# Layer-norm bias product of the spatial-gating unit moved from weight-unit tiles to whole-row tiles, inside a software-pipelined Strassen–Winograd block kernel

A Trainium2 kernel in Tile, reviewed for correctness before it was run.

## The reference

~~~python
import jax, jax.numpy as jnp
from jax import lax
import numpy as np
D_MODEL = 1024
BATCH = 1
SEQ = 2048
DEPTH = 1
CONV_WIDTH = 3
CONV_DIM = D_MODEL
CONV_GROUPS = 8
SGU_DIM = D_MODEL
SGU_HEADS = 8
SGU_HEAD_DIM = SGU_DIM // SGU_HEADS
CHUNK = 128
N_BRANCHES = 2
D_FF = 4 * D_MODEL
IN_COLS = 3 * CONV_DIM + 2 * SGU_DIM + N_BRANCHES * D_MODEL
EPS = 1e-6
kernel_name = "hybrid_shortconv_chunked_sgu_block"
SPLIT_POINTS = [
    CONV_DIM,
    2 * CONV_DIM,
    3 * CONV_DIM,
    3 * CONV_DIM + SGU_DIM,
    3 * CONV_DIM + 2 * SGU_DIM,
    3 * CONV_DIM + 2 * SGU_DIM + D_MODEL,
]
def rms_norm(x, g):
    xf = x.astype(jnp.float32)
    y = xf * lax.rsqrt(jnp.mean(xf * xf, axis=-1, keepdims=True) + EPS)
    return (y * g.astype(jnp.float32)).astype(x.dtype)
def layer_norm(x, g, b):
    xf = x.astype(jnp.float32)
    mu = jnp.mean(xf, axis=-1, keepdims=True)
    xc = xf - mu
    var = jnp.mean(xc * xc, axis=-1, keepdims=True)
    y = xc * lax.rsqrt(var + EPS) * g.astype(jnp.float32) + b.astype(jnp.float32)
    return y.astype(x.dtype)
def causal_depthwise_conv(z, w):
    seq = z.shape[1]
    zp = jnp.pad(z, ((0, 0), (CONV_WIDTH - 1, 0), (0, 0)))
    y = w[0] * zp[:, 0:seq]
    for k in range(1, CONV_WIDTH):
        y = y + w[k] * zp[:, k:k + seq]
    return y
def chunked_spatial_gating(u, v, w_s, b_s, ln_g, ln_b):
    bsz, seq, _ = v.shape
    n_chunks = seq // CHUNK
    vn = layer_norm(v, ln_g, ln_b).reshape(bsz, n_chunks, CHUNK, SGU_HEADS, SGU_HEAD_DIM)
    causal_mask = jnp.tril(jnp.ones((CHUNK, CHUNK), dtype=w_s.dtype))
    mixed = jnp.einsum('hts,bnshd->bnthd', w_s * causal_mask, vn)
    mixed = mixed + jnp.transpose(b_s)[None, None, :, :, None]
    return u * mixed.reshape(bsz, seq, SGU_DIM)
def setup_inputs(seed: int = 0) -> dict:
    key = jax.random.key(seed)
    ks = jax.random.split(key, 14)
    f32 = jnp.float32
    x = jax.random.normal(ks[0], (BATCH, SEQ, D_MODEL), f32)
    norm_mix = 1.0 + 0.02 * jax.random.normal(ks[1], (DEPTH, D_MODEL), f32)
    w_in = jax.random.normal(ks[2], (DEPTH, D_MODEL, IN_COLS), f32) * D_MODEL ** -0.5
    conv_w = jax.random.normal(ks[3], (DEPTH, CONV_WIDTH, CONV_DIM), f32) * CONV_WIDTH ** -0.5
    sgu_w = jax.random.normal(ks[4], (DEPTH, SGU_HEADS, CHUNK, CHUNK), f32) * CHUNK ** -0.5
    sgu_b = 1.0 + 0.02 * jax.random.normal(ks[5], (DEPTH, SGU_HEADS, CHUNK), f32)
    sgu_ln_g = 1.0 + 0.02 * jax.random.normal(ks[6], (DEPTH, SGU_DIM), f32)
    sgu_ln_b = 0.02 * jax.random.normal(ks[7], (DEPTH, SGU_DIM), f32)
    w_out = jax.random.normal(ks[8], (DEPTH, D_MODEL, D_MODEL), f32) * D_MODEL ** -0.5
    norm_mlp = 1.0 + 0.02 * jax.random.normal(ks[9], (DEPTH, D_MODEL), f32)
    w_ff1 = jax.random.normal(ks[10], (DEPTH, D_MODEL, D_FF), f32) * D_MODEL ** -0.5
    w_ff2 = jax.random.normal(ks[11], (DEPTH, D_FF, D_MODEL), f32) * D_FF ** -0.5
    final_norm = 1.0 + 0.02 * jax.random.normal(ks[12], (D_MODEL,), f32)
    return {
        "x": x, "norm_mix": norm_mix, "w_in": w_in, "conv_w": conv_w,
        "sgu_w": sgu_w, "sgu_b": sgu_b, "sgu_ln_g": sgu_ln_g, "sgu_ln_b": sgu_ln_b,
        "w_out": w_out, "norm_mlp": norm_mlp, "w_ff1": w_ff1, "w_ff2": w_ff2,
        "final_norm": final_norm,
    }
def reference(x, norm_mix, w_in, conv_w, sgu_w, sgu_b, sgu_ln_g, sgu_ln_b,
              w_out, norm_mlp, w_ff1, w_ff2, final_norm):
    for l in range(DEPTH):
        h = rms_norm(x, norm_mix[l])
        proj = jnp.einsum('bsd,dc->bsc', h, w_in[l])
        c_gate, b_gate, a_in, u, v, g_a, g_b = jnp.split(proj, SPLIT_POINTS, axis=-1)
        y_a = b_gate * causal_depthwise_conv(c_gate * a_in, conv_w[l])
        y_b = chunked_spatial_gating(jax.nn.gelu(u), jax.nn.gelu(v), sgu_w[l], sgu_b[l],
                                     sgu_ln_g[l], sgu_ln_b[l])
        merged = jax.nn.sigmoid(g_a) * y_a + jax.nn.sigmoid(g_b) * y_b
        x = x + jnp.einsum('bsd,de->bse', merged, w_out[l])
        h = rms_norm(x, norm_mlp[l])
        hid = jnp.square(jax.nn.relu(jnp.einsum('bsd,df->bsf', h, w_ff1[l])))
        x = x + jnp.einsum('bsf,fd->bsd', hid, w_ff2[l])
    return rms_norm(x, final_norm)
_first_inputs = setup_inputs
def setup_inputs(seed=0):
    import zlib
    import numpy as np
    out = dict(_first_inputs(seed))
    spreads = {}
    factors = {'norm_mix': 2.697,
     'sgu_b': 35.988,
     'sgu_ln_g': 52.123,
     'sgu_ln_b': 54.375,
     'norm_mlp': 12.8,
     'final_norm': 8.237}
    for name, (base, spread) in spreads.items():
        noise = np.random.default_rng([zlib.crc32(name.encode()), seed]).standard_normal(out[name].shape)
        drawn = base * np.exp(spread * noise) if base else spread * noise
        out[name] = __import__('jax').numpy.asarray(drawn.astype(out[name].dtype))
    for name, factor in factors.items():
        out[name] = (out[name] * factor).astype(out[name].dtype)
    return out
_narrow_inputs = setup_inputs
def setup_inputs(seed=0):
    out = dict(_narrow_inputs(seed))
    wider = {'sgu_b': 3.86, 'sgu_ln_g': 4.08, 'sgu_ln_b': 4.08, 'final_norm': 3.21}
    for name, times in wider.items():
        mean = out[name].mean()
        out[name] = (mean + times * (out[name] - mean)).astype(out[name].dtype)
    return out
_drawn_inputs = setup_inputs
def setup_inputs(seed=0):
    import zlib
    import numpy as np
    out = dict(_drawn_inputs(seed))
    spreads = {}
    factors = {}
    for name, (base, spread) in spreads.items():
        noise = np.random.default_rng([zlib.crc32(name.encode()), seed]).standard_normal(out[name].shape)
        drawn = base * np.exp(spread * noise) if base else spread * noise
        out[name] = __import__('jax').numpy.asarray(drawn.astype(out[name].dtype))
    for name, factor in factors.items():
        out[name] = (out[name] * factor).astype(out[name].dtype)
    return out
~~~

## The kernel before

This version deadlocked:

~~~text
DeadlockException: Deadlock detected!
Tile wu_100_593 (needed by I-594, InstActivation from kernel.py::89) is waiting for a slot of tag 'wu' of pool 'wunit' (bufs=4); all of that tag's slots are held by wu_65_468, wu_81_522, wu_91_565, wu_97_586.
Tile rq_128_778 (needed by I-779, InstDMACopy from kernel.py::407) is waiting for a slot of tag 'rq' of pool 'rawq' (bufs=9); all of that tag's slots are held by rq_106_640, rq_112_675, rq_117_709, rq_123_744, rq_60_440, rq_64_466, rq_80_520, rq_90_563, rq_96_584.
If the tiles on a line above must be live at the same time, raise bufs= for their tag or give some of them another tag.
  line 833, in kernel: with _tile.TileContext(nc) as tc:
~~~

~~~python
from contextlib import ExitStack
import concourse.bass as bass
import concourse.tile as tile
from concourse import mybir
from concourse.masks import make_identity
from concourse._compat import with_exitstack
F32 = mybir.dt.float32
F32R = mybir.dt.float32r
BF16 = mybir.dt.bfloat16
AF = mybir.ActivationFunctionType
ALU = mybir.AluOpType
P = 128
D = 1024
KT = D // P
EPS = 1e-6
HB = 512
BLK = 2 * HB
CH = HB // P
WARM = 20
NF = 32
NPAIR = NF // 2
ORDER = "1674253"
GROUP = {"1": "b", "6": "b", "7": "b", "4": "b", "2": "d", "5": "c", "3": "c"}
QUARTER = {"2": (0, 0), "3": (0, 1), "4": (1, 0), "5": (1, 1)}
C_SEG, B_SEG, A_SEG, U_SEG, V_SEG, GA_SEG, GB_SEG = range(7)
G_MIX, G_MLP, G_CONV, G_LN = 0, 1, 2, 5
@with_exitstack
def hybrid_block_kernel(
    ctx: ExitStack,
    tc: tile.TileContext,
    x: bass.AP,
    norm_mix: bass.AP,
    w_in: bass.AP,
    conv_w: bass.AP,
    sgu_w: bass.AP,
    sgu_b: bass.AP,
    sgu_ln_g: bass.AP,
    sgu_ln_b: bass.AP,
    w_out: bass.AP,
    norm_mlp: bass.AP,
    w_ff1: bass.AP,
    w_ff2: bass.AP,
    final_norm: bass.AP,
    out: bass.AP,
):
    nc = tc.nc
    x, out = x[0], out[0]
    w_in, w_out, w_ff1, w_ff2 = w_in[0], w_out[0], w_ff1[0], w_ff2[0]
    S = x.shape[0]
    NBLK = S // BLK
    H = sgu_w.shape[1]
    lo, hi = slice(0, HB), slice(HB, D)
    def pool(name, bufs, **kw):
        return ctx.enter_context(tc.tile_pool(name=name, bufs=bufs, reuse_waits="tile", **kw))
    const = pool("const", 1)
    stat = pool("stat", 12)
    psum = ctx.enter_context(tc.tile_pool(name="psum", bufs=8, space=bass.MemoryType.PSUM))
    hold = pool("hold", 1)
    wunit = pool("wunit", 4)
    rawq = pool("rawq", 9)
    half = pool("half", 8)
    big = pool("big", 12)
    count = [0]
    def nm(s):
        count[0] += 1
        return f"{s}_{count[0]}"
    def slot(dt=F32):
        return big.tile([P, D], dt, tag="big", name=nm("big"))
    def hf(dt=F32):
        return half.tile([P, HB], dt, tag="hf", name=nm("hf"))
    def rq():
        return rawq.tile([P, HB], F32, tag="rq", name=nm("rq"))
    def wtile():
        return wunit.tile([P, 2, HB], F32R, tag="wu", name=nm("wu"))
    def bank():
        return psum.tile([P, HB], F32, tag="ps", name=nm("ps"))
    def small(n):
        return stat.tile([P, n], F32, tag=f"st{n}", name=nm("st"))
    def held(place, dt=F32R):
        shape = [P, 2, CH, HB] if dt == F32R else [P, CH, D]
        return hold.tile(shape, dt, tag=f"hold{place}", name=nm("hold"))
    def add(o, a, b):
        nc.vector.tensor_tensor(o, a, b, ALU.add)
    def sub(o, a, b):
        nc.vector.tensor_tensor(o, a, b, ALU.subtract)
    def mul(o, a, b):
        nc.vector.tensor_tensor(o, a, b, ALU.mult)
    def copy(o, a):
        nc.scalar.activation(o, a, AF.Copy)
    def split(h, l, src):
        copy(h, src)
        sub(l, src, h.bitcast(F32))
    def split_new(src):
        u = wtile()
        split(u[:, 0, :], u[:, 1, :], src)
        return u
    def passes(ps, stat_of, mov_of, first, last, goes_on=False):
        for n, (a, b) in enumerate(((0, 0), (0, 1), (1, 0))):
            nc.tensor.matmul(
                ps,
                lhsT=stat_of(a),
                rhs=mov_of(b),
                start=first and n == 0,
                stop=last and n == 2,
                skip_group_check=goes_on,
            )
    ident = const.tile([P, P], F32, name="ident")
    make_identity(nc, ident)
    mhalf = const.tile([P, 1], F32, name="mhalf")
    nc.gpsimd.memset(mhalf, -0.5)
    junk = const.tile([P, D], BF16, name="junk")
    vecs = const.tile([P, 6 * KT], F32, name="vecs")
    zt = const.tile([P, 2, 2 + BLK], F32, name="zt")
    tails = const.tile([P, KT, 2], F32, name="tails")
    def dram(name, shape):
        return tc.dram_tile(shape, F32, name=name)
    blocks = range(NBLK)
    x1d = [[dram(f"x1d{b}_{i}", [P, D]) for i in range(2 * CH)] for b in blocks]
    h1d = [{p: dram(f"h1d{b}_{p}", [P, CH, HB]) for p in ORDER + "x"} for b in blocks]
    h2d = [{p: dram(f"h2d{b}_{p}", [P, CH, HB]) for p in ORDER} for b in blocks]
    mixd = [[dram(f"mixd{b}_{h}", [P, BLK]) for h in range(H)] for b in blocks]
    md = [{p: dram(f"md{b}_{p}", [P, CH, HB]) for p in ORDER} for b in blocks]
    hidd = [{p: dram(f"hidd{b}_{p}", [P, NPAIR, HB]) for p in ORDER} for b in blocks]
    sgd = [dram(f"sgd{i}", [P, D]) for i in range(3)]
    def vec(row, k):
        return vecs[:, row * KT + k : row * KT + k + 1]
    def load_vecs():
        rows = const.tile([6 * KT, P], F32, name="vec_rows")
        for n, v in ((G_MIX, norm_mix[0]), (G_MLP, norm_mlp[0]), (G_LN, sgu_ln_g[0])):
            nc.sync.dma_start(
                out=rows[n * KT : (n + 1) * KT, :], in_=v.rearrange("(k p) -> k p", p=P)
            )
        nc.sync.dma_start(
            out=rows[G_CONV * KT : (G_CONV + 3) * KT, :],
            in_=conv_w[0].rearrange("w (k p) -> (w k) p", p=P),
        )
        ps = bank()
        nc.tensor.transpose(ps[:, : 6 * KT], rows, ident[: 6 * KT, : 6 * KT])
        nc.vector.tensor_copy(vecs, ps[:, : 6 * KT])
    def rstd_of(ssq):
        v = small(1)
        nc.vector.tensor_scalar(v, ssq, 1.0 / D, EPS, ALU.mult, ALU.add)
        r = small(1)
        nc.gpsimd.tensor_tensor(r, v, mhalf, ALU.pow)
        return r
    def rms_row(t):
        ssq = small(1)
        nc.scalar.activation(junk, t, AF.Square, accum_out=ssq)
        nc.vector.tensor_scalar(t, t, rstd_of(ssq), None, ALU.mult)
    def quarter_jobs(row_of, g_row, dst, first_too=False):
        st = {}
        def begin(i):
            t = slot()
            nc.sync.dma_start(out=t, in_=row_of(i))
            rms_row(t)
            st[i] = t
        def turned(i):
            t, a = st.pop(i), slot()
            for k0 in (0, CH):
                ps = bank()
                for k in range(CH):
                    nc.tensor.transpose(
                        ps[:, k * P : (k + 1) * P], t[:, (k0 + k) * P : (k0 + k + 1) * P], ident
                    )
                g = vecs[:, g_row * KT + k0 : g_row * KT + k0 + CH]
                nc.vector.tensor_tensor(
                    a[:, k0 * P : (k0 + CH) * P].rearrange("p (k t) -> p k t", k=CH),
                    ps.rearrange("p (k t) -> p k t", k=CH),
                    g.unsqueeze(2).to_broadcast([P, CH, P]),
                    ALU.mult,
                )
            st["a", i] = a
        def sums(r):
            a1, a2 = st.pop(("a", r)), st.pop(("a", r + CH))
            a11, a12, a21, a22 = a1[:, lo], a1[:, hi], a2[:, lo], a2[:, hi]
            def sink(p, a):
                nc.gpsimd.dma_start(out=dst[p][:, r, :], in_=a)
            sink("1", a11)
            s1, s2, s3, s4 = hf(), hf(), hf(), hf()
            add(s1, a21, a22)
            sub(s2, s1, a11)
            sink("6", s2)
            sub(s3, a11, a21)
            sink("7", s3)
            sink("4", a22)
            sink("2", a12)
            sink("5", s1)
            sub(s4, a12, s2)
            sink("3", s4)
            if first_too:
                sink("x", a21)
        out = []
        for r in range(CH):
            for i in (r, r + CH):
                out += [lambda i=i: begin(i), lambda i=i: turned(i)]
            out.append(lambda r=r: sums(r))
        return out
    def quarters(hq, src, p, place=None):
        parts = []
        def load():
            for r in range(CH):
                t = rq()
                nc.sync.dma_start(out=t, in_=src[p][:, r, :])
                parts.append(t)
        def prep():
            t = held(place or p)
            for r, part in enumerate(parts):
                tr = slice(r * P, (r + 1) * P)
                split(t[:, 0, :, tr], t[:, 1, :, tr], part.rearrange("p (k t) -> p k t", k=CH))
            hq[p] = t
        return load, prep
    def step(load, prep, run):
        return {"load": load, "prep": prep, "run": run, "before": []}
    def nothing():
        pass
    def bring(s, load, prep):
        f, g = s["load"], s["prep"]
        s["load"] = lambda: (load(), f())
        s["prep"] = lambda: (prep(), g())
    def drive(steps, loads_ahead, prep_ahead):
        nl, npre = 0, 0
        for s, st in enumerate(steps):
            while nl < min(len(steps), s + loads_ahead + 1):
                steps[nl]["load"]()
                nl += 1
            while npre < min(len(steps), s + prep_ahead + 1):
                steps[npre]["prep"]()
                npre += 1
            for f in st["before"]:
                f()
            st["run"]()
    def weight_sums(p, raw, st, keep):
        b11, b12, b21, b22 = raw
        if p == "6":
            sub(b11, b12, b11)
            sub(b12, b22, b12)
        if p == "6" or (p == "4" and not keep):
            t = hf()
            sub(t, b22, b11)
            st["t2"] = t
        if p == "4":
            sub(st["t2"], b21, st["t2"])
        return {
            "1": b11, "6": st.get("t2"), "7": b12, "4": st.get("t2"),
            "2": b21, "5": b11, "3": b22,
        }[p]
    def pair_steps(hq, cols, sink):
        raw, units, st = [], {}, {}
        def load():
            for n in range(2):
                for k in range(2):
                    t = rq()
                    src = cols[n][k * HB : (k + 1) * HB, :]
                    nc.sync.dma_start(
                        out=t.rearrange("p (k c) -> p k c", k=CH),
                        in_=src.rearrange("(k p) c -> p k c", p=P),
                    )
                    raw.append(t)
        def prep(p):
            b11, b21, b12, b22 = raw
            units[p] = split_new(weight_sums(p, (b11, b12, b21, b22), st, True))
        def run(p):
            first = p in "125"
            if first:
                st[GROUP[p]] = bank()
            ps = st[GROUP[p]]
            u, h = units.pop(p), hq[p]
            for k in range(CH):
                passes(
                    ps,
                    lambda a: u[:, a, k * P : (k + 1) * P],
                    lambda b: h[:, b, k, :],
                    first and k == 0,
                    k == CH - 1,
                    not first,
                )
            if p in "167":
                st["s" + p] = hf()
                copy(st["s" + p], ps)
            else:
                m, n = QUARTER[p]
                sink(m, n, ps, {"2": st["s1"], "3": st["s6"], "5": st["s7"], "4": None}[p])
        return {
            p: step(load if p == "1" else nothing, lambda p=p: prep(p), lambda p=p: run(p))
            for p in ORDER
        }
    def stagger(pairs):
        place = {}
        for i, pr in enumerate(pairs):
            for n, p in enumerate(ORDER):
                place[7 * i + 2 * n + 1] = pr[p]
        return [place[k] for k in sorted(place)]
    def plus(t, ps, addend):
        if addend is None:
            return ps
        add(t, ps, addend)
        return t
    sg = {}
    def load_sgu():
        wt = slot()
        w3 = wt.rearrange("p (h s) -> p h s", h=H)
        nc.sync.dma_start(out=w3, in_=sgu_w[0].rearrange("h t s -> t h s"))
        mask = rq()[:, :P]
        nc.gpsimd.memset(mask, 1.0)
        nc.gpsimd.affine_select(
            out=mask,
            in_=mask,
            pattern=[[-1, P]],
            compare_op=ALU.is_ge,
            fill=0.0,
            base=0,
            channel_multiplier=1,
        )
        for h in range(H):
            mul(w3[:, h, :], w3[:, h, :], mask)
        sg["w3"] = w3
    def turn_sgu():
        w3 = sg.pop("w3")
        sg["w"] = []
        for q in range(H // 4):
            t = slot(F32R)
            t4 = t.rearrange("p (h a t) -> p h a t", h=4, a=2)
            ps = bank()
            for i in range(4):
                nc.tensor.transpose(ps[:, i * P : (i + 1) * P], w3[:, 4 * q + i, :], ident)
            ps3 = ps.rearrange("p (h t) -> p h t", h=4)
            copy(t4[:, :, 0, :], ps3)
            sub(t4[:, :, 1, :], ps3, t4[:, :, 0, :].bitcast(F32))
            nc.gpsimd.dma_start(out=sgd[q], in_=t.bitcast(F32))
            sg["w"].append(t)
    def sgu_product(h, parts):
        ps = bank()
        for c in range(2):
            o = ps[:, c * 2 * P : (c + 1) * 2 * P]
            r = sg["w"][(h + c) // 4][:, (h + c) % 4 * 2 * P : ((h + c) % 4 + 1) * 2 * P]
            for n, part in enumerate(parts):
                nc.tensor.matmul(o, lhsT=part(h + c), rhs=r, start=n == 0, stop=n == 1)
        return ps.rearrange("p (c a t) -> p c a t", c=2, a=2)
    def sgu_bias():
        lnb, t = slot(), slot()
        nc.sync.dma_start(out=lnb, in_=sgu_ln_b[0].partition_broadcast(P))
        nc.sync.dma_start(out=t, in_=sgu_b[0].rearrange("h t -> (h t)").partition_broadcast(P))
        for q in range(2):
            u = split_new(lnb[:, q * HB : (q + 1) * HB])
            for h in (4 * q, 4 * q + 2):
                parts = [
                    lambda g, a=a: u[:, a, (g - 4 * q) * P : (g - 4 * q + 1) * P] for a in range(2)
                ]
                p4 = sgu_product(h, parts)
                th = t[:, h * P : (h + 2) * P].rearrange("p (c t) -> p c t", c=2)
                add(th, p4[:, :, 0, :], th)
                add(th, p4[:, :, 1, :], th)
        nc.gpsimd.dma_start(out=sgd[2], in_=t)
        sg["bias"] = t
    def reload_sgu():
        sg["w"] = []
        for q in range(2):
            t = slot(F32R)
            nc.sync.dma_start(out=t.bitcast(F32), in_=sgd[q])
            sg["w"].append(t)
        sg["bias"] = slot()
        nc.sync.dma_start(out=sg["bias"], in_=sgd[2])
    def ln_jobs(blk, m, gv, sums):
        st = {}
        def norm(i):
            t = gv[i]
            mu, nmu, ssq = small(1), small(1), small(1)
            add(mu, sums[:, 2 * i : 2 * i + 1], sums[:, 2 * i + 1 : 2 * i + 2])
            nc.vector.tensor_scalar(nmu, mu, -1.0 / D, None, ALU.mult)
            nc.vector.tensor_scalar(t, t, nmu, None, ALU.add)
            nc.scalar.activation(junk, t, AF.Square, accum_out=ssq)
            nc.vector.tensor_scalar(t, t, rstd_of(ssq), None, ALU.mult)
            vh, vl = slot(F32R), slot(F32R)
            split(vh, vl, t)
            gv[i] = None
            st[i] = (vh, vl)
        def mix(i, q):
            vh, vl = st[i]
            t = hf()
            t3 = t.rearrange("p (h t) -> p h t", h=4)
            for c in (0, 2):
                h = 4 * q + c
                parts = [lambda g, v=v: v[:, g * P : (g + 1) * P] for v in (vh, vl)]
                p4 = sgu_product(h, parts)
                for e in range(2):
                    g, o = vec(G_LN, h + e), t3[:, c + e, :]
                    b = sg["bias"][:, (h + e) * P : (h + e + 1) * P]
                    nc.vector.scalar_tensor_tensor(o, p4[:, e, 1, :], g, b, ALU.mult, ALU.add)
                    nc.vector.scalar_tensor_tensor(o, p4[:, e, 0, :], g, o, ALU.mult, ALU.add)
                    c0 = m * HB + i * P
                    nc.gpsimd.dma_start(out=mixd[blk][h + e][:, c0 : c0 + P], in_=o)
            if q == 1:
                st.pop(i)
        jobs = []
        for i in range(CH):
            jobs += [lambda i=i: norm(i), nothing, lambda i=i: mix(i, 0), lambda i=i: mix(i, 1)]
        return jobs
    def v_steps(blk, hq, done):
        steps = []
        for m in range(2):
            st = {}
            for h in range(2):
                for k in range(KT):
                    def load(k=k, h=h, r=[]):
                        t = rq()
                        c0 = V_SEG * D + h * HB
                        nc.sync.dma_start(out=t, in_=w_in[k * P : (k + 1) * P, c0 : c0 + HB])
                        return t
                    box = {}
                    def prep(box=box):
                        box["u"] = split_new(box.pop("raw"))
                    def run(m=m, h=h, k=k, box=box, st=st):
                        if h == 0 and k == 0:
                            st["gv"], st["sums"] = [None] * CH, small(2 * CH)
                        if k == 0:
                            st["banks"] = [bank() for _ in range(CH)]
                        u = box.pop("u")
                        a_of = hq[("12", "x4")[m][k // CH]]
                        for i in range(CH):
                            passes(
                                st["banks"][i],
                                lambda a: a_of[:, a, k % CH, i * P : (i + 1) * P],
                                lambda b: u[:, b, :],
                                k == 0,
                                k == KT - 1,
                            )
                        if k < KT - 1:
                            return
                        for i in range(CH):
                            if h == 0:
                                st["gv"][i] = slot()
                            nc.scalar.activation(
                                st["gv"][i][:, h * HB : (h + 1) * HB],
                                st["banks"][i],
                                AF.Gelu_apprx_tanh,
                                accum_out=st["sums"][:, 2 * i + h : 2 * i + h + 1],
                            )
                        if h == 1:
                            done(m, st["gv"], st["sums"])
                    steps.append(
                        step(lambda f=load, box=box: box.update(raw=f()), prep, run)
                    )
        return steps
    def in_steps(blk, hq):
        pairs = []
        for j in range(CH):
            st = {}
            def tok(m):
                return slice(m * HB, (m + 1) * HB)
            def ztok(m):
                return slice(2 + m * HB, 2 + (m + 1) * HB)
            def start(j=j, st=st):
                st["cs"] = [slot() for _ in range(2)]
                for n in range(2):
                    if blk == 0:
                        nc.gpsimd.memset(zt[:, n, 0:2], 0.0)
                    else:
                        nc.gpsimd.tensor_copy(zt[:, n, 0:2], tails[:, j + CH * n, :])
            def c_sink(m, n, ps, a, st=st):
                o = st["cs"][n][:, tok(m)]
                if a is None:
                    copy(o, ps)
                else:
                    add(o, ps, a)
            def a_sink(m, n, ps, a, j=j, st=st):
                z, c = zt[:, n, ztok(m)], st["cs"][n][:, tok(m)]
                mul(z, plus(z, ps, a), c)
                if (m, n) == QUARTER[ORDER[-1]]:
                    st.pop("cs")
                    st["y"] = [slot() for _ in range(2)]
                    for e in range(2):
                        y, k = st["y"][e], j + CH * e
                        nc.scalar.activation(
                            y, zt[:, e, 0:BLK], AF.Copy, scale=vec(G_CONV, k)
                        )
                        for w in (1, 2):
                            nc.vector.scalar_tensor_tensor(
                                y, zt[:, e, w : w + BLK], vec(G_CONV + w, k), y, ALU.mult, ALU.add
                            )
                        if blk + 1 < NBLK:
                            nc.gpsimd.tensor_copy(tails[:, k, :], zt[:, e, BLK : BLK + 2])
            def b_sink(m, n, ps, a, st=st):
                y = st["y"][n][:, tok(m)]
                mul(y, y, plus(hf() if a is not None else None, ps, a))
            def gate(act, name, last, m, n, ps, a, j=j, st=st):
                t = hf()
                nc.scalar.activation(t, plus(t, ps, a), act)
                o = st[name][n][:, tok(m)]
                mul(o, o, t)
                if last and (m, n) == QUARTER[ORDER[-1]]:
                    finish(j, st)
            def load_mix(j=j, st=st):
                st["mix"] = [slot() for _ in range(2)]
                for n in range(2):
                    nc.gpsimd.dma_start(out=st["mix"][n], in_=mixd[blk][j + CH * n])
            def finish(j, st):
                y1, y2 = st.pop("y")
                m1, m2 = st.pop("mix")
                add(y1, y1, m1)
                add(y2, y2, m2)
                a11, a21, a12, a22 = y1[:, lo], y1[:, hi], y2[:, lo], y2[:, hi]
                s1, s2, s3, s4 = m1[:, lo], m1[:, hi], m2[:, lo], m2[:, hi]
                add(s1, a21, a22)
                sub(s3, a11, a21)
                sub(s2, s1, a11)
                sub(s4, a12, s2)
                for p, src in zip(ORDER, (a11, s2, s3, a22, a12, s1, s4)):
                    nc.gpsimd.dma_start(out=md[blk][p][:, j, :], in_=src)
            def u_gate(*a, last, j=j, st=st, gate=gate):
                gate(AF.Gelu_apprx_tanh, "mix", last, *a)
            def ga_gate(*a, last, gate=gate):
                gate(AF.Sigmoid, "y", last, *a)
            def gb_gate(*a, last, gate=gate):
                gate(AF.Sigmoid, "mix", last, *a)
            def with_last(f, last):
                return lambda m, n, ps, a: f(m, n, ps, a, last=last)
            if j % 2 == 0:
                order = [
                    (C_SEG, c_sink), (A_SEG, a_sink), (U_SEG, with_last(u_gate, False)),
                    (B_SEG, b_sink), (GA_SEG, with_last(ga_gate, False)),
                    (GB_SEG, with_last(gb_gate, True)),
                ]
            else:
                order = [
                    (C_SEG, c_sink), (A_SEG, a_sink), (GB_SEG, with_last(gb_gate, False)),
                    (B_SEG, b_sink), (GA_SEG, with_last(ga_gate, False)),
                    (U_SEG, with_last(u_gate, True)),
                ]
            for n, (seg, sink) in enumerate(order):
                cols = [
                    w_in[:, seg * D + (j + CH * e) * P : seg * D + (j + CH * e + 1) * P]
                    for e in range(2)
                ]
                pr = pair_steps(hq, cols, sink)
                if n == 0:
                    pr["4"]["before"].append(start)
                if n == 2:
                    pr["7"]["before"].append(load_mix)
                pairs.append(pr)
        return stagger(pairs)
    def row_steps(a_src, w, rows_of, nk, i0, x1, places, finish):
        wrows, hid, banks, units, hraw = ({}, {}), {}, {}, {}, {}
        np_ = (nk + CH - 1) // CH
        def load(p, n):
            if p in "16":
                e = "16".index(p)
                if n % CH == 0:
                    wrows[e][n // CH] = held(places[e][n // CH], F32)
                r0 = rows_of(i0 + n)[e]
                nc.sync.dma_start(out=wrows[e][n // CH][:, n % CH, :], in_=w[r0 : r0 + P, :])
            t = rq()
            nc.sync.dma_start(out=t, in_=a_src[p][:, i0 + n, :])
            hraw[p, n] = t
        def prep(p, n):
            if n % CH == 0:
                hid[p, n // CH] = held(places[2]())
            h = hid[p, n // CH]
            split(h[:, 0, n % CH, :], h[:, 1, n % CH, :], hraw.pop((p, n)))
            w1 = wrows[0][n // CH][:, n % CH, :]
            raw = (w1[:, lo], w1[:, hi], None, None)
            if p != "1":
                w2 = wrows[1][n // CH][:, n % CH, :]
                raw = raw[:2] + (w2[:, lo], w2[:, hi])
            units[p, n] = split_new(weight_sums(p, raw, {}, False))
        def run(p, n):
            first = p in "125"
            if first and n == 0:
                banks[GROUP[p]] = [bank() for _ in range(CH)]
            u = units.pop((p, n))
            h = hid[p, n // CH]
            for r in range(CH):
                passes(
                    banks[GROUP[p]][r],
                    lambda a: h[:, a, n % CH, r * P : (r + 1) * P],
                    lambda b: u[:, b, :],
                    first and n == 0,
                    n == nk - 1,
                    not first,
                )
            if n < nk - 1:
                return
            for r in range(CH):
                m, c = {"1": (0, 0), "6": (0, 1), "7": (1, 1)}.get(p) or QUARTER[p]
                t = x1[r + m * CH][:, c * HB : (c + 1) * HB]
                add(t, banks[GROUP[p]][r], t)
                if p not in "167":
                    finish(r + m * CH, c)
        return [
            step(
                lambda p=p, n=n: load(p, n),
                lambda p=p, n=n: prep(p, n),
                lambda p=p, n=n: run(p, n),
            )
            for p in ORDER
            for n in range(nk)
        ]
    def rows_in(x1, src):
        for i in range(2 * CH):
            x1[i] = slot()
            nc.sync.dma_start(out=x1[i], in_=src(i))
    def rotate(names):
        k = [0]
        def nxt():
            k[0] += 1
            return names[(k[0] - 1) % len(names)]
        return nxt
    def out_steps(blk, nxt):
        x1, halves = [None] * (2 * CH), set()
        def finish(i, h):
            if (i, 1 - h) in halves:
                nc.gpsimd.dma_start(out=x1d[blk][i], in_=x1[i])
                x1[i] = None
            halves.add((i, h))
        steps = row_steps(
            md[blk], w_out, lambda i: (i * P, (i + CH) * P), CH, 0, x1, ("1", "6", nxt), finish
        )
        r0 = blk * BLK
        steps[1]["before"].append(
            lambda: rows_in(x1, lambda i: x[r0 + i * P : r0 + (i + 1) * P, :])
        )
        return steps
    def ff1_steps(blk, hq):
        def one(i):
            st = {}
            def sink(m, n, ps, a):
                if not st:
                    st["m"] = [slot(), slot()]
                t = st["m"][n][:, m * HB : (m + 1) * HB]
                nc.scalar.activation(t, plus(t, ps, a), AF.Relu)
                nc.scalar.activation(t, t, AF.Square)
                if (m, n) != QUARTER[ORDER[-1]]:
                    return
                m1, m2 = st["m"]
                a11, a21, a12, a22 = m1[:, lo], m1[:, hi], m2[:, lo], m2[:, hi]
                s12, s34 = slot(), slot()
                s1, s2, s3, s4 = s12[:, lo], s12[:, hi], s34[:, lo], s34[:, hi]
                add(s1, a21, a22)
                sub(s3, a11, a21)
                sub(s2, s1, a11)
                sub(s4, a12, s2)
                for p, src in zip(ORDER, (a11, s2, s3, a22, a12, s1, s4)):
                    nc.gpsimd.dma_start(out=hidd[blk][p][:, i, :], in_=src)
            return sink
        return stagger(
            [
                pair_steps(
                    hq, [w_ff1[:, (2 * i + n) * P : (2 * i + n + 1) * P] for n in range(2)], one(i)
                )
                for i in range(NPAIR)
            ]
        )
    def ff2_steps(blk, nxt):
        x1, fs = [None] * (2 * CH), {}
        sums = {}
        def finish(i, h):
            if not sums:
                sums["t"] = small(2 * CH)
                sums["fin"] = slot()
                nc.sync.dma_start(out=sums["fin"], in_=final_norm.partition_broadcast(P))
            fin = sums["fin"]
            t = x1[i]
            th = t[:, h * HB : (h + 1) * HB]
            ssq = small(1)
            nc.scalar.activation(junk[:, :HB], th, AF.Square, accum_out=ssq)
            mul_fin = lambda: mul(th, th, fin[:, h * HB : (h + 1) * HB])
            if i not in fs:
                fs[i] = sums["t"][:, i : i + 1]
                nc.vector.tensor_scalar(fs[i], ssq, 1.0 / D, EPS, ALU.mult, ALU.add)
                mul_fin()
                return
            v, r = small(1), small(1)
            nc.vector.scalar_tensor_tensor(v, ssq, 1.0 / D, fs[i], ALU.mult, ALU.add)
            nc.gpsimd.tensor_tensor(r, v, mhalf, ALU.pow)
            mul_fin()
            r0 = blk * BLK + i * P
            nc.scalar.activation(t[:, lo], t[:, lo], AF.Copy, scale=r)
            nc.scalar.dma_start(out=out[r0 : r0 + P, lo], in_=t[:, lo])
            nc.vector.tensor_scalar(t[:, hi], t[:, hi], r, None, ALU.mult)
            nc.scalar.dma_start(out=out[r0 : r0 + P, hi], in_=t[:, hi])
        steps = []
        for chunk in range(2):
            nk = NPAIR // 2
            steps += row_steps(
                hidd[blk],
                w_ff2,
                lambda i: (2 * i * P, (2 * i + 1) * P),
                nk,
                chunk * nk,
                x1,
                ("16", "72", nxt),
                finish if chunk == 1 else lambda i, h: None,
            )
        steps[2]["before"].append(lambda: rows_in(x1, lambda i: x1d[blk][i]))
        return steps
    wz = wtile()
    nc.vector.memset(wz.bitcast(F32), 0.0)
    ps = bank()
    for _ in range(WARM):
        nc.tensor.matmul(ps, lhsT=wz[:, 0, :P], rhs=wz[:, 0, :], start=True, stop=True)
    hqs = [{} for _ in blocks]
    h0, first = hqs[0], {}
    def first_rows(m):
        t = held("67"[m], F32)
        for i in range(CH):
            r0 = m * HB + i * P
            nc.sync.dma_start(out=t[:, i, :], in_=x[r0 : r0 + P, :])
        first["rows", m] = t
    def first_norm(m):
        for i in range(CH):
            rms_row(first["rows", m][:, i, :])
    def first_turn(m, k):
        t = first["rows", m]
        p = ("12", "x4")[m][k // CH]
        if k % CH == 0:
            h0[p] = held("3" if p == "x" else p)
        ps = bank()
        for i in range(CH):
            nc.tensor.transpose(ps[:, i * P : (i + 1) * P], t[:, i, k * P : (k + 1) * P], ident)
        g = vec(G_MIX, k)
        hh, hl = h0[p][:, 0, k % CH, :], h0[p][:, 1, k % CH, :]
        nc.scalar.activation(hh, ps, AF.Copy, scale=g)
        nc.vector.scalar_tensor_tensor(hl, ps, g, hh.bitcast(F32), ALU.mult, ALU.subtract)
        if m == 0:
            a = hf()
        else:
            if k % 2 == 0:
                first["pair"] = slot()
            a = first["pair"][:, (k % 2) * HB : (k % 2 + 1) * HB]
        nc.scalar.activation(a, ps, AF.Copy, scale=g)
        first[p, k % CH] = a
    def first_sums(k):
        a11, a12, a21, a22 = [first.pop((p, k)) for p in "12x4"]
        add(a22, a21, a22)
        sub(a21, a11, a21)
        sub(a11, a22, a11)
        sub(a12, a12, a11)
        first["4", k] = a12
        for p, a in (("6", a11), ("7", a21), ("5", a22)):
            if k == 0:
                h0[p] = held(p)
            split(h0[p][:, 0, k, :], h0[p][:, 1, k, :], a)
    def first_last():
        h0["3"] = held("3")
        for k in range(CH):
            split(h0["3"][:, 0, k, :], h0["3"][:, 1, k, :], first.pop(("4", k)))
    first_rows(0)
    load_vecs()
    late = {}
    def done(blk):
        def f(m, gv, sums):
            late[blk, m] = ln_jobs(blk, m, gv, sums)
        return f
    def at(steps, n, f):
        steps[n]["before"].append(f)
    def spread(steps, n0, every, count, jobs_of):
        for i in range(count):
            at(steps, int(n0 + i * every), lambda i=i: jobs_of()[i]())
    phases = []
    for blk in blocks:
        hq = hqs[blk]
        v, inn = v_steps(blk, hq, done(blk)), in_steps(blk, hq)
        if blk == 0:
            for k in range(2, KT):
                at(v, k - 1, lambda k=k: first_turn(0, k))
            at(v, 1, lambda: first_rows(1))
            at(v, 2, lambda: load_sgu())
            at(v, 6, lambda: first_norm(1))
            at(v, 7, turn_sgu)
            at(v, 9, sgu_bias)
            for k in range(KT):
                at(v, 10 + k // 2, lambda k=k: first_turn(1, k))
            for k in range(CH):
                at(v, 15 + 3 * k, lambda k=k: first_sums(k))
            bring(inn[0], nothing, nothing)
            at(inn, 0, first_last)
        else:
            at(v, 0, reload_sgu)
            for n, (p, place) in enumerate((("1", None), ("2", None), ("x", "3"), ("4", None))):
                bring(v[n * 4 + (n > 1) * 8], *quarters(hq, h1d[blk], p, place))
            for n, p in enumerate("675"):
                bring(v[22 + 3 * n], *quarters(hq, h1d[blk], p))
            bring(inn[4], *quarters(hq, h1d[blk], "3"))
        spread(v, 17, 0.9, 16, lambda blk=blk: late[blk, 0])
        spread(inn, 0, 0.8, 16, lambda blk=blk: late[blk, 1])
        if blk + 1 < NBLK:
            r0 = (blk + 1) * BLK
            jobs = quarter_jobs(
                lambda i, r0=r0: x[r0 + i * P : r0 + (i + 1) * P, :], G_MIX, h1d[blk + 1], True
            )
            spread(inn, 44, 5, len(jobs), lambda jobs=jobs: jobs)
        phases += v + inn
    def h2_jobs(blk):
        return quarter_jobs(lambda i: x1d[blk][i], G_MLP, h2d[blk])
    hqs = [{} for _ in blocks]
    outs = [out_steps(blk, rotate("74253")) for blk in blocks]
    ff1s = [ff1_steps(blk, hqs[blk]) for blk in blocks]
    for blk in blocks:
        for n, p in enumerate(ORDER):
            bring(ff1s[blk][(0, 1, 2, 3, 4, 6, 8)[n]], *quarters(hqs[blk], h2d[blk], p))
    jobs = h2_jobs(0)
    spread(outs[1], 6, 1, len(jobs), lambda jobs=jobs: jobs)
    jobs2 = h2_jobs(1)
    spread(ff1s[0], 16, 4, len(jobs2), lambda: jobs2)
    for ph in outs + ff1s + [ff2_steps(blk, rotate("425" if False else "453")) for blk in blocks]:
        phases += ph
    first_norm(0)
    for k in range(2):
        first_turn(0, k)
    drive(phases, 8, 3)
_INS = [
    "x", "norm_mix", "w_in", "conv_w", "sgu_w", "sgu_b", "sgu_ln_g", "sgu_ln_b",
    "w_out", "norm_mlp", "w_ff1", "w_ff2", "final_norm",
]
def kernel(**inputs):
    import numpy as _np
    import concourse.bacc as _bacc
    import concourse.tile as _tile
    from concourse.bass_utils import run_bass_kernel_spmd as _run
    nc = _bacc.Bacc(
        "TRN2", target_bir_lowering=False, num_devices=1, dynamic_dma_scratch_size=1024
    )
    arrays, args = {}, []
    for name in _INS:
        a = _np.ascontiguousarray(inputs[name])
        arrays[f"in_{name}_dram"] = a
        args.append(
            nc.dram_tensor(
                f"in_{name}_dram", a.shape, mybir.dt.from_np(a.dtype), kind="ExternalInput"
            ).ap()
        )
    shape = tuple(inputs["x"].shape)
    args.append(nc.dram_tensor("out_dram", shape, F32, kind="ExternalOutput").ap())
    with _tile.TileContext(nc) as tc:
        with tc.manual_schedule(engines={mybir.EngineType.PE, mybir.EngineType.SP}):
            hybrid_block_kernel(tc, *args)
    r = _run(nc, [arrays], core_ids=[0])
    return r.results[0]["out_dram"]
~~~

## The change

The change frees the bias precomputation from the four-slot `wu` tag, whose slots are all taken by weight units prepared three steps ahead. `sgu_bias` now splits the whole broadcast `sgu_ln_b` row into a high and a low F32R tile taken from the twelve-slot `big` pool. One loop then runs the four two-head products against the resident masked weights and adds them to the `sgu_b` rows. The rest of the pipeline, with loads eight steps ahead and preparations three ahead, stays as it was.

~~~diff
--- before.py
+++ after.py
@@ -339,18 +339,16 @@
     def sgu_bias():
         lnb, t = slot(), slot()
         nc.sync.dma_start(out=lnb, in_=sgu_ln_b[0].partition_broadcast(P))
         nc.sync.dma_start(out=t, in_=sgu_b[0].rearrange("h t -> (h t)").partition_broadcast(P))
-        for q in range(2):
-            u = split_new(lnb[:, q * HB : (q + 1) * HB])
-            for h in (4 * q, 4 * q + 2):
-                parts = [
-                    lambda g, a=a: u[:, a, (g - 4 * q) * P : (g - 4 * q + 1) * P] for a in range(2)
-                ]
-                p4 = sgu_product(h, parts)
-                th = t[:, h * P : (h + 2) * P].rearrange("p (c t) -> p c t", c=2)
-                add(th, p4[:, :, 0, :], th)
-                add(th, p4[:, :, 1, :], th)
+        bh, bl = slot(F32R), slot(F32R)
+        split(bh, bl, lnb)
+        parts = [lambda g, v=v: v[:, g * P : (g + 1) * P] for v in (bh, bl)]
+        for h in range(0, H, 2):
+            p4 = sgu_product(h, parts)
+            th = t[:, h * P : (h + 2) * P].rearrange("p (c t) -> p c t", c=2)
+            add(th, p4[:, :, 0, :], th)
+            add(th, p4[:, :, 1, :], th)
         nc.gpsimd.dma_start(out=sgd[2], in_=t)
         sg["bias"] = t
     def reload_sgu():
         sg["w"] = []
~~~

## The check

The check is the build for the chip, then a run in the instruction-level simulator with its race detector on. The run must end, and the outputs must be finite and agree with the reference within bounds. The ways it can end:

A. it passes
B. a data race: two accesses to the same memory (SBUF, PSUM or DRAM) that nothing orders, a PSUM bank conflict among them
C. a semaphore race: a wait that different increments can meet, or an increment or clear that is not ordered with a wait and can change what the wait sees
D. deadlock or hang: instructions wait on each other for ever, whether the build finds the cycle, the simulator stops, or the run times out
E. NaN or inf turns up in an output or on the way
F. wrong values: finite, but they differ from the reference by more than the check allows
G. a read of memory that was never written or still holds another tile's data, or an access out of bounds
H. the build refuses the kernel: no space, an operand or instruction that the hardware rules do not allow, or a check of the builder such as low-precision accumulation
I. the chip stops the program with an error

## The review, before the run

**The reported cycle.** At v[9], `wu` holds the units of steps 9 to 12. The old `split_new` asked for a fifth, ahead of run 9 on the in-order PE. The new `bh, bl = slot(F32R), slot(F32R)` takes no `wu`, so that cycle is gone.

**`big` (12).**
- At v[9] the live tiles are two `sg["w"]`, four `gv`, `lnb`, `t`, `bh` and `bl`: 10.
- By v[13] they are w×2, bias, gv×4 and four `first["pair"]`: 11.
- `norm(0)` at v[17] wants two more, 13 in all. `vl` must wait for `first_sums(1)` at v[18], which is only ACT/DVE work on existing tiles. Those engines may reorder, so this is a stall and not a cycle.
- Later peaks: `rows_in` 8 plus `h2_jobs` 3 = 11, and `ff2` 8 + `fin` = 9.

**`rq` (9).** In `pair_steps`, pair i's fourth load would be the tenth live tile. It waits one step for the prep of "5" of pair i-2, which needs nothing later on SP. Quarter parts are freed one by one as they are split. At out1[20..24] SP can still reach `begin(3)` and `begin(7)` before PE needs them: row-step `rq` tiles are freed by the split into `hold` and need no `wu`.

**`hf` (8).** Eight are held by `first_turn(0, k)`, and two are free again before the first `mix` at v[18]. `sums` peaks at 5 + 3.

**`hold`, PSUM.** Each place is released by a PE run or prep that waits on no later SP work. The last hid of `ff2_0` and the first of `ff2_1` share "4", which is only a stall. At most eight banks are needed. Each `start` in `sgu_product` follows the end of the neighbouring column group.

**New arithmetic.** `part(h + c)` slices columns `g*P:(g+1)*P` of the full row, which is the right head. Both splits multiply both halves of `r`, and the two adds give lnb[d]·Σw + sgu_b. The Winograd signs close as well: "4" uses B21−T2, and the groups give U2 and U3.

**Least trusted place: h2d of block 0, across out1 and ff1.** The producers are placed by `spread(outs[1], 6, 1, len(jobs), ...)`. There are 20 jobs, so `sums(0..3)` run at out1[10], [15], [20] and [25]. Only `sums(r)` writes `dst[p][:, r, :]`.

The consumers are `quarters(hqs[blk], h2d[blk], p)`, brought onto `ff1s[0]` steps (0,1,2,3,4,6,8). `bring` puts their DMAs in `load`, and `drive(phases, 8, 3)` issues each load eight steps early, ahead of that step's `before` jobs. out1 has 28 steps, so:

- "1" is loaded at out1[20]: r=2 and r=3 are not yet written.
- "6", "7", "4" and "2" are loaded at out1[21] to [24]: r=3 is not yet written.
- "5" at out1[26] and "3" at ff1[0] come after `sums(3)` and are safe.

SP keeps program order, and dependencies come from program order too. The read precedes the write, so Tile orders the write after the read (WAR) and the load never waits for its data. Each affected load fetches a `[P, HB]` slice of DRAM that nothing has written.

The other hand-overs are in time. h1d of block 1 is complete at inn[139] and loaded from inn[160]. h2d of block 1 is complete at ff1_0[92] and loaded from ff1_0[104].

The simulator fills unwritten memory with NaN. It flows through `split` into `hq["1"]`, into the shared "b" banks, `hidd`, and block 0's output. The old version never ran, because its build stopped in scheduling, so the earlier deadlock hid this. No race should show, since the accesses are ordered, only the wrong way round. The remaining doubt is whether the report names the NaN or the unwritten read.

Chances: A 4%, B 2%, C 1%, D 11%, E 46%, F 6%, G 27%, H 2%, I 1%.

Forecast: E

## The result

The version produced NaN or inf.

~~~text
NonfiniteError: h2d0_1_126 has 65536 nan elements, 100%
~~~

## The repair

A later version passed the same check. Against the failing version:

~~~diff
--- before.py
+++ after.py
@@ -796,10 +796,10 @@
         for n, p in enumerate(ORDER):
             bring(ff1s[blk][(0, 1, 2, 3, 4, 6, 8)[n]], *quarters(hqs[blk], h2d[blk], p))
     jobs = h2_jobs(0)
-    spread(outs[1], 6, 1, len(jobs), lambda jobs=jobs: jobs)
+    spread(outs[1], 1, 0.8, len(jobs), lambda jobs=jobs: jobs)
     jobs2 = h2_jobs(1)
     spread(ff1s[0], 16, 4, len(jobs2), lambda: jobs2)
-    for ph in outs + ff1s + [ff2_steps(blk, rotate("425" if False else "453")) for blk in blocks]:
+    for ph in outs + ff1s + [ff2_steps(blk, rotate("453")) for blk in blocks]:
         phases += ph
     first_norm(0)
     for k in range(2):
~~~

## Why

**The fault.** The lines that cause it are outside the edited function. They are `spread(outs[1], 6, 1, len(jobs), lambda jobs=jobs: jobs)`, the `bring(ff1s[blk][(0, 1, 2, 3, 4, 6, 8)[n]], *quarters(hqs[blk], h2d[blk], p))` loop, and `drive(phases, 8, 3)`. Together they read parts of block 0's `h2d` before the code that writes them.

**Producers.** `quarter_jobs` returns five jobs per `r`, and the fifth is `sums(r)`, the only writer of `dst[p][:, r, :]`. `spread` puts job i before step 6 + i of the second out phase. So `sums(0)` to `sums(3)` run at out1[10], [15], [20] and [25].

**Consumers.** Out1 has 7 × 4 = 28 steps, and ff1 of block 0 follows it. `bring` adds the quarter reads to a step's `load`, and `drive` issues a load eight steps early, ahead of that step's `before` jobs.
- Quarter "1", on ff1[0], is read at out1[20]. `sums(2)` runs later in that same step and `sums(3)` five steps later, so slices r=2 and r=3 are unwritten.
- "6", "7", "4" and "2" are read at out1[21] to [24], each with r=3 unwritten.
- "5" is read at out1[26] and "3" at ff1[0], after all the sums.

That makes six early slice reads. SP is under `manual_schedule`, so it keeps this order. Tile takes dependencies from program order, so it can only make the later write wait for the earlier read. Nothing in this code makes the read wait for its data.

**The message.** `h2d0_1_126 has 65536 nan elements, 100%` names the tile `h2d0_1`, which is block 0, quarter "1". The tile has 128 × 4 × 512 elements, and 65536 = 128 × 512 is one `[P, HB]` slice. By code order the first bad read is r=2 of that quarter. The simulator fills never-written memory with NaN, which gives 100%.

The text does not say whether a read or a write was checked; `sink("1", a11)` moves the same count. The repair decides this. It moves the producers earlier, changes no arithmetic, and the run passes.

**The change under review** did what it set out to do: the program reached the simulator, so the `wu` cycle is gone. The placement at fault was already in the earlier version, whose build stopped on the deadlock before any data moved.

**The repair.** `spread(outs[1], 1, 0.8, len(jobs), ...)` puts job i at int(1 + 0.8·i). `sums(0)` to `sums(3)` then land at out1[4], [8], [12] and [16]. The first read is still at out1[20], so every slice is written before it is read in code order, and Tile makes the read wait for the write.

The earlier start is legal. `begin(0)` at out1[1] reads `x1d[0]` rows, whose last stores are issued by the run of out0[27]. This is a cure and does not merely quiet the check.

`rotate("425" if False else "453")` becoming `rotate("453")` has no effect, since the condition always picked "453".

**Not settled.** The printout does not give the slice index. The run stopped at its first report, so nothing shows what the race detector would have said later.

## On a chip

It would do harm on a chip: by the code, six loads would fetch whatever bytes those DRAM slices held, and block 0's MLP, and so its output, would be computed from them. Those bytes need not be NaN, so the result could be finite and wrong without any error; this rests on the code alone, and no run on a chip is shown.

## The review in hindsight

The review was right in both letter and place. The deciding step was to put producers and consumers on one step axis: "`sums(0..3)` run at out1[10], [15], [20] and [25]" against "`"1"` is loaded at out1[20]". It counted the eight-step lead of `drive` and noticed that loads come before the `before` jobs of the same step. That second point is what makes r=2 of quarter "1" unwritten as well.

It also looked past the edited function. The diff touches only `sgu_bias`, and closing the `wu`, `big` and `rq` questions alone would have pointed to a pass.

It left open "whether the report names the NaN or the unwritten read" and split its chances 46 to 27 between E and G. It followed the NaN on through `split`, the banks and `hidd` to block 0's output, while the tool stopped at `h2d0_1` itself. That is earlier on the same path and no error in the argument.

## What to carry to other kernels

In a software pipeline that issues loads several steps ahead, compare each producer's step with the consumer's step minus the lead, and check which comes first inside a shared step. A framework that takes dependencies from program order cannot repair a read coded before its write; it only makes the write wait. When a change clears a build-time deadlock, review the whole program, because a version whose build stops has run no part of it.
